# A change to a kernel

A Trainium2 kernel in raw Bass. Each change is traced through the code before it is run; then its result is given, and at the end why.

## The inputs

From the reference program:

~~~python
D_MODEL = 1024
BATCH = 1
SEQ = 1024
DEPTH = 1
N_META = 16
EPS = 1e-6
POOL_WINDOWS = (2, 4, 8, 16)
N_POOL_GROUPS = 4
D_POOL = D_MODEL // 2
POOL_GROUP = D_POOL // N_POOL_GROUPS
N_HEADS = 8
D_LAT = D_MODEL // 8
N_IDX_HEADS = 8
D_IDX = 32
INDEX_SCALE = (N_IDX_HEADS ** -0.5) * (D_IDX ** -0.5)
ATTN_SCALE = D_LAT ** -0.5
Q_BLOCK = 128
TOP_K_MAX = 256
D_CONV = D_MODEL // 2
CONV_WIDTH = 3
N_BRANCH = 3
D_FF = -(-8 * D_MODEL // (3 * 256)) * 256
SPLITS = (D_POOL, N_HEADS * D_LAT, D_LAT, N_IDX_HEADS * D_IDX, D_IDX,
          N_IDX_HEADS, D_CONV, D_CONV, D_CONV, N_BRANCH * D_MODEL)
N_IN = sum(SPLITS)
MEM_LEN = 256
HEAD_DIM = 64
CHUNK = 128
A_GROUPS = 4
A_WIDTH = D_MODEL // 2
A_GROUP_W = A_WIDTH // A_GROUPS
SWA_HEADS = 4
SWA_KV_HEADS = 2
SWA_WIDTH = SWA_HEADS * HEAD_DIM
SWA_KV_WIDTH = SWA_KV_HEADS * HEAD_DIM
WINDOW = 128
MEM_HEADS = 4
MEM_WIDTH = MEM_HEADS * HEAD_DIM
MIX_WIDTH = A_WIDTH + SWA_WIDTH + MEM_WIDTH
N_BUCKETS = 32
NEG = -1e30
def setup_inputs(seed=0):
    out = dict(first_inputs(seed))
    for name, value in second_inputs(seed + 1).items():
        if name != "x":
            out[name + "_2"] = value
    return out
def setup_inputs(seed=0):
    import zlib
    import numpy as np
    out = dict(_drawn_inputs(seed))
    spreads = {}
    factors = {'b_gate': 8.0,
     'kv_norm_g': 3.459,
     'mem_norm_g_2': 8.0,
     'v_norm_g_2': 17.576,
     'v_norm_b_2': 41.808,
     'attn_sinks_2': 129.772,
     'b_spatial_2': 5.51,
     'rel_bias_2': 28.044}
    for name, (base, spread) in spreads.items():
        noise = np.random.default_rng([zlib.crc32(name.encode()), seed]).standard_normal(out[name].shape)
        drawn = base * np.exp(spread * noise) if base else spread * noise
        out[name] = __import__('jax').numpy.asarray(drawn.astype(out[name].dtype))
    for name, factor in factors.items():
        out[name] = (out[name] * factor).astype(out[name].dtype)
    return out
~~~

## The kernel

This version passes the check below. Parts that the changes do not touch are left out, as marked.

~~~python
from contextlib import ExitStack
import numpy as np
import concourse.bass as bass
from concourse import mybir
ALU = mybir.AluOpType
ACT = mybir.ActivationFunctionType
F32 = mybir.dt.float32
F32R = mybir.dt.float32r
P = 128
D = 1024
KD = D // P
S = 1024
META = 16
T = S + META
# ... lines 15 to 22 left out
NB = S // P
# ... lines 24 to 80 left out
def second_plan():
# ... lines 82 to 103 left out
    for k in range(KD):
        panel(("wout", k), 2 * NB if k == KD - 1 else 0)
# ... lines 106 to 120 left out
def build(nc, I, out, scratch):
# ... lines 122 to 165 left out
    with ExitStack() as ctx:
# ... lines 167 to 174 left out
        x_hi = place("x_hi", [P, KD, T], F32R)
        x_lo = place("x_lo", [P, KD, T], F32R)
# ... lines 177 to 180 left out
        SC_AT = [sum(block_keys(a) for a in range(b)) for b in range(NB + 1)]
        score = place("score", [P, SC_AT[NB]], F32)
# ... lines 183 to 193 left out
        w_tok = place("w_tok", [P, NB, 8], F32)
# ... lines 195 to 216 left out
        osum = place("osum", [P, 3, NB], F32)
# ... lines 218 to 278 left out
        def xb(low, prod, k):
# ... lines 280 to 282 left out
            return (x_lo if low else x_hi)[:, m + k, t0:t0 + BANK]
# ... lines 284 to 298 left out
        def sr(low, s):
            k = s % SLOTS
            if s >= 5 * HJ - 1:
                return (x_lo if low else x_hi)[:, k, BANK:S]
            return x_hi[:, k, 0:BANK] if not low else x_lo[:, k, 0:BANK] if k < 4 else x_hi[:, k + 2, 0:BANK]
# ... lines 304 to 309 left out
        RS = 1152 + 2 * KD * T * 4 + 6 * KD * P * 4
# ... lines 311 to 313 left out
        vln_lo = place("vln_lo", [P, NB, BANK], F32R, RA + 16 * S)
        vd_hi = place("vd_hi", [P, NB, 2, P], F32R, RA)
        vd_lo = place("vd_lo", [P, NB, 2, P], F32R, RA + 8 * S)
        kd_hi = place("kd_hi", [P, 2, S], F32R, RA + 16 * S)
        kd_lo = place("kd_lo", [P, 2, S], F32R, RA + 24 * S)
        wy = place("wy", [P, NB, BANK], F32, RA)
        mem_junk = place("mem_junk", [P, 2, D], F32, W_RAW + 16 * S)
        av_s = place("av_s", [P, 4, S], F32, RB)
        vln_hi = place("vln_hi", [P, NB, BANK], F32R, RB + 16 * S)
# ... lines 323 to 326 left out
        x2_tok = place("x2_tok", [P, NB, D], F32, RB)
        yz = place("yz", [P, KD, S], F32, RS)
# ... lines 329 to 359 left out
        ps = ctx.enter_context(nc.psum_tensor("ps", [P, 8, BANK], F32))
# ... lines 361 to 381 left out
        trans_full, pthi_done, ptlo_done, pv_step = sem("trans_full"), sem("pthi_done"), sem("ptlo_done"), sem("pv_step")
# ... lines 383 to 397 left out
        pvg_done = sem("pvg_done")
# ... lines 399 to 405 left out
        SCORES = [(b, k0 + ch * w, w, hg) for b in range(NB) for k0, nch, w in pieces(b) for ch in range(nch) for hg in range(2)]
# ... lines 407 to 415 left out
        GROUPS = [(b, g) for b in range(NB) for g in range(2)]
# ... lines 417 to 458 left out
        mqhi_done, MQHI_0 = qhi_done, NB
# ... lines 460 to 489 left out
        yloa_done, YLOA_0 = mlo_done, 2 * KD
        vlnlo_done, VLNLO_0 = pooled_done, 4
        kdlo_done, KDLO_0 = brlo_done, 12
        ylob_done, YLOB_0 = qlo_done, NB
# ... lines 494 to 516 left out
        UNITS2 = [(b, kind) for b in range(NB) for kind in range(2)]
        def key_chunks(n):
            return [1] if n == 0 else [0, 1]
        TURN_AT = {t: i for i, t in enumerate((n, kc) for n in range(len(UNITS2)) for kc in key_chunks(n))}
# ... lines 521 to 610 left out
        def _(sp):
# ... lines 612 to 779 left out
            for key in PANELS2[6:]:
# ... lines 781 to 785 left out
                if key == ("wout", 2):
                    for n in range(4):
                        sp.wait_ge(x2_store[n], 32)
                    sp.wait_ge(lg_full, LG_0 + len(UNITS2))
# ... lines 790 to 792 left out
                    sp.wait_ge(pv_full, PV_0 + len(UNITS2))
                    sp.dma_start(fg_row[:, :], I["final_g"].partition_broadcast(P)).then_inc(x2_load, 16)
            for b in range(NB):
# ... lines 796 to 801 left out
        def _(pe):
# ... lines 803 to 860 left out
            def first_tile(kind, j, group, between=None):
# ... lines 862 to 865 left out
                for k in range(KD):
                    for i, (w, r) in enumerate(((w_hi, x_hi), (w_hi, x_lo), (w_lo, x_hi))):
# ... lines 868 to 881 left out
            for m in range(2):
                product(("qi", m), x_hi, x_lo, REAL)
# ... lines 884 to 889 left out
            for r in range(NB):
# ... lines 891 to 904 left out
            def scored_product(kind, m, chunks):
# ... lines 906 to 908 left out
                product((kind, m), x_hi, x_lo, chunks, behind=behind)
# ... lines 910 to 929 left out
            for m in range(KD):
                product(("g0", m), x_hi, x_lo, REAL)
# ... lines 932 to 934 left out
            for m in range(4):
                product(("cc", m), x_hi, x_lo, FULL)
                product(("cu", m), x_hi, x_lo, FULL)
                product(("cb", m), x_hi, x_lo, REAL)
            for m in range(KD):
                product(("g2", m), x_hi, x_lo, REAL)
# ... lines 941 to 957 left out
            def dense(i, parts=(0, 1)):
# ... lines 959 to 975 left out
                for k in [k for part in parts for k in range(4 * part, 4 * part + 4)]:
                    for e, (w, r) in enumerate(((w_hi, x_hi), (w_hi, x_lo), (w_lo, x_hi))):
# ... lines 978 to 1029 left out
            for m in range(KD):
                product(("wb1", m), x_hi, x_lo, [(BANK, BANK)])
# ... lines 1032 to 1039 left out
            for h in range(2):
                for m in range(KD):
                    product(("wo%d" % h, m), x_hi, x_lo, [HALF[h]], ready=KD * h if m == 0 else None)
# ... lines 1043 to 1160 left out
            def panel2(key):
                for j, (t0, w) in enumerate(HALF):
                    linear(key, j, x_hi, x_lo, t0, w)
# ... lines 1164 to 1170 left out
            def both_panels(j, t0):
# ... lines 1172 to 1175 left out
                for k in range(KD):
                    pe.wait_ge(nlo_odd if k % 2 else nlo_even, 4 * j + k // 2 + 1)
                    for m in range(2):
                        for i, (wt, r) in enumerate(((w_hi, x_hi), (w_hi, x_lo), (w_lo, x_hi))):
# ... lines 1180 to 1186 left out
            linear(("au", 0), 0, x_hi, x_lo, 0, BANK)
# ... lines 1188 to 1203 left out
            linear(("au", 1), 0, x_hi, x_lo, 0, BANK)
# ... lines 1205 to 1225 left out
            for m in range(4):
                linear(("av", m), 0, x_hi, x_lo, 0, BANK, (lambda: turn_values(2 * m - 1)) if m else None)
                linear(("av", m), 1, x_hi, x_lo, BANK, BANK)
                turn_values(2 * m)
            linear(("au", 2), 0, x_hi, x_lo, 0, BANK, lambda: turn_values(7))
# ... lines 1231 to 1234 left out
            linear(("au", 2), 1, x_hi, x_lo, BANK, BANK)
            spatial(0)
            linear(("au", 3), 0, x_hi, x_lo, 0, BANK)
            spatial(1)
            spatial(2)
            linear(("au", 3), 1, x_hi, x_lo, BANK, BANK)
            spatial(3)
            spatial(4)
            linear(("sk", 0), 0, x_hi, x_lo, 0, BANK)
            spatial(5)
            spatial(6)
            linear(("sk", 0), 1, x_hi, x_lo, BANK, BANK)
            spatial(7)
            panel2(("sv", 0))
            pe.wait_ge(svf_done, SVF_0 + 2)
            for n in range(2):
                b = upper(("svt", n))
                for c in range(4):
                    mm = pe.transpose(ps[:, b, P * c:P * c + P], sv_f[:, BANK * n + P * c:BANK * n + P * c + P], ident[:, :])
                mm.then_inc(up_full, 1)
            for kind in ("sq", "mq"):
                for m in range(2):
                    panel2((kind, m))
            for m in range(4, 8):
                panel2(("z", m))
            pe.wait_ge(sqlo_done, SQLO_0 + 4)
            pe.wait_ge(mqlo_done, MQLO_0 + 4)
            pe.wait_ge(kdlo_done, KDLO_0 + 1)
            pe.wait_ge(mklo_done, MKLO_0 + 2)
            pe.wait_ge(svlo_done, SVLO_0 + 4)
            pe.wait_ge(sp_sum, SPSUM_0 + 8)
            pe.wait_ge(mvtlo_done, MVTLO_0 + 1)
            def logits2(n):
                blk, kind = UNITS2[n]
                if n >= 1:
                    pe.wait_ge(e2_done, E2_0 + 4 * n)
                q_parts, k_parts = ((mq_hi, mq_lo), (mk_hi, mk_lo)) if kind else ((sq_hi, sq_lo), (kd_hi, kd_lo))
                a, z = (0, MEM) if kind else (P * max(blk - 1, 0), P * blk + P)
                for c, (i, (x, y)), u in [(c, e, u) for c in range(2) for e in enumerate(((0, 0), (0, 1), (1, 0))) for u in range(2)]:
                        r0, h = DH * u, 2 * c + u
                        o = 2 * P * c + 2 * P - (z - a)
                        mm = pe.matmul(ps[:, 4 + h % 2, o:o + z - a], q_parts[x][r0:r0 + DH, c, P * blk:P * blk + P],
                                       k_parts[y][r0:r0 + DH, c, a:z], start=i == 0, stop=i == 2)
                mm.then_inc(lg_full, 1)
            def turn2(n):
                pe.wait_ge(pn_done, PN_0 + 4 * n + 4)
                for kc in key_chunks(n):
                    if n >= 1 and (n - 1, kc) in TURN_AT:
                        pe.wait_ge(p2lo_done, P2LO_0 + TURN_AT[n - 1, kc] + 1)
                    for h in range(4):
                        mm = pe.transpose(ps[:, 6 + kc, P * h:P * h + P], p_s[:, n % 2, 2 * (h % 2) + h // 2, P * kc:P * kc + P], ident[:, :])
                    mm.then_inc(pt_full, 1)
            def values2(n):
                blk, kind = UNITS2[n]
                if n >= 1:
                    pe.wait_ge(pvg_done, 2 * n)
                pe.wait_ge(p2lo_done, P2LO_0 + TURN_AT[n, 1] + 1)
                for c in range(2):
                    chunks = key_chunks(n)
                    for kc in chunks:
                        if kind:
                            v_hi, v_lo = mv_hi[:, kc, P * c:P * c + P], mv_lo[:, kc, P * c:P * c + P]
                        else:
                            v_hi, v_lo = vd_hi[:, blk - 1 + kc, c, :], vd_lo[:, blk - 1 + kc, c, :]
                        for i, (a, r) in enumerate(((v_hi, p2_hi), (v_hi, p2_lo), (v_lo, p2_hi))):
                            mm = pe.matmul(ps[:, 3, 2 * P * c:2 * P * c + 2 * P], a, r[:, kc, 2 * P * c:2 * P * c + 2 * P],
                                           start=kc == chunks[0] and i == 0, stop=kc == chunks[-1] and i == 2)
                mm.then_inc(pv_full, 1)
            logits2(0)
            for n in range(len(UNITS2)):
                if n + 1 < len(UNITS2):
                    logits2(n + 1)
                turn2(n)
                linear(("z", n // 4), n % 4, x_hi, x_lo, 2 * P * (n % 4), 2 * P)
                values2(n)
            def out_step(half, k, b):
                hi, lo = out_weights(k)
                for i, (y, w) in enumerate(((x_hi, hi), (x_lo, hi), (x_hi, lo))):
                    mm = pe.matmul(ps[:, b, :], y[:, k, P * b:P * b + P], w[:, half * BANK:half * BANK + BANK],
                                   start=k == 0 and i == 0, stop=k == KD - 1 and i == 2)
                return mm
            for k in range(KD):
                pe.wait_ge(wlo_done, AT2["wout", k] + 1)
                pe.wait_ge(ylob_done if k % 2 else yloa_done, (YLOB_0 if k % 2 else YLOA_0) + k // 2 + 1)
                for b in range(NB):
                    mm = out_step(0, k, b)
                    if k == KD - 1:
                        mm.then_inc(lin_full, 1)
            for b in range(NB):
                pe.wait_ge(wy_done, WY_0 + b + 1)
                for k in range(KD):
                    mm = out_step(1, k, b)
                mm.then_inc(lin_full, 1)
        @block.scalar
        def _(act):
            def split(p):
                if p >= PB2 + len(PANELS2):
                    return
                act.wait_ge(raw_load[p % 2], 16 * (p // 2 + 1))
                if p >= 2:
                    act.wait_ge(lin_full, through(p - 2))
                act.copy(w_hi[:, p % 2, 0:width(p)], w_raw[:, p % 2, 0:width(p)]).then_inc(whi_done, 1)
            def split_behind(key):
                split(PANEL_AT[key] + 2)
            def tile(key, j):
                act.wait_ge(lin_full, TILE_AT[key, j] + 1)
                return tile_bank(key, j)
            for name, row in VEC.items():
                n = int(np.prod(I[name].shape)) // P
                a = I[name]
                a = a.rearrange("(n p) -> n p", p=P) if len(a.shape) == 1 else (
                    a[0].rearrange("(n p) -> n p", p=P) if len(a.shape) == 2 else a[0].rearrange("t (n p) -> (t n) p", p=P))
                act.dma_start(vec_rows[row:row + n, :], a).then_inc(vec_load, 16)
            act.wait_ge(vec_full, 1)
            act.copy(vec[:, :], ps[:, 7, 0:rows]).then_inc(vec_ready, 1)
            def squared(r):
                k = tile_rows(r)
                act.wait_ge(x_load[r], 32 if r == 0 else 16)
                if r >= 2:
                    act.wait_ge(sq_done, r - 1)
                act.activation(junk[0:k, r % 2, :], x_tok[0:k, r, :], ACT.Square, accum_out=ss[0:k, r:r + 1]).then_inc(sq_done, 1)
            for gi, (t0, tiles, w) in enumerate(XGROUPS):
                for r in tiles:
                    squared(r)
                if gi == 1:
                    for c in range(4):
                        act.wait_ge(xr_full, KD + c + 1)
                        act.copy(xt_f[:, c, BANK:2 * BANK], ps[:, c, :]).then_inc(xr_act, 1)
                k = tile_rows(tiles[0])
                act.wait_ge(inv_done, gi + 1)
                act.activation(rstd[0:k, tiles[0]:tiles[-1] + 1], rstd[0:k, tiles[0]:tiles[-1] + 1], ACT.Sqrt).then_inc(rt_done, 1)
            act.wait_ge(xr_full, 2 * KD + 1)
            act.copy(xt_f[:, :, 2 * BANK:T], ps[:, 3, 0:P].rearrange("p (c t) -> p c t", t=META)).then_inc(xr_act, 1)
            split(0)
            split(1)
            act.wait_ge(vec_ready, 1)
            n = 0
            for t0, tiles, w in XGROUPS:
                for c in range(KD):
                    act.wait_ge(xt_full, n + 1)
                    act.activation(x_hi[:, c, t0:t0 + w], ps[:, 4 + n % 4, 0:w], ACT.Copy, scale=v("norm1_g", c)).then_inc(xhi_done, 1)
                    n += 1
            for j, (t0, w) in enumerate(FULL):
                b = tile(("c", 0), j)
                act.activation(c_sq[:, t0:t0 + w], ps[:, b, 0:w], ACT.Square).then_inc(csq_done, 1)
                act.copy(c_raw[:, t0:t0 + w], ps[:, b, 0:w]).then_inc(craw_done, 1)
            split_behind(("c", 0))
            for j, (t0, w) in enumerate(FULL):
                b = tile(("kw", 0), j)
                real = max(t0, META)
                act.copy(w_row[32:40, real - META:t0 + w - META], ps[32:40, b, real - t0:w])
                act.copy(ki_f[0:32, t0:t0 + w], ps[0:32, b, 0:w]).then_inc(kif_done, 1)
            split_behind(("kw", 0))
            for m in range(2):
                for j, (t0, w) in enumerate(HALF):
                    b = tile(("qi", m), j)
                    act.copy(qi_hi[:, m, t0:t0 + w], ps[:, b, 0:w]).then_inc(qihi_done, 1)
                split_behind(("qi", m))
            act.wait_ge(ki_copies, 48)
            act.copy(ki_hi[:, :], ki_f[:, :]).then_inc(kihi_done, 1)
            b = tile(("wtok", 0), 0)
            act.mul(w_tok[:, :, :], ps[:, b, 0:64].rearrange("p (r h) -> p r h", h=8), IDX_SCALE).then_inc(wtok_done, 1)
            def rectified(kind, m, j, half):
                for n in scores_behind(kind, m, j, half):
                    w = SCORES[n][2]
                    for r in range(4):
                        act.wait_ge(pair_full, n + 1)
                        if n:
# ... lines 1403 to 1533 left out
            for g, (blk, hg) in enumerate(GROUPS):
# ... lines 1535 to 1556 left out
                if hg == 0 and blk + 2 < NB:
# ... lines 1558 to 1771 left out
            def u_tile(m, j):
                t0, w = HALF[j]
                b = tile2(("au", m), j)
                act.activation(yz[:, m, t0:t0 + w], ps[:, b, :], ACT.Gelu_apprx_tanh).then_inc(au_done, 1)
# ... lines 1776 to 1866 left out
            for m in range(4, 8):
                for j, (t0, w) in enumerate(HALF):
                    b = tile2(("z", m), j)
                    act.activation(yz[:, m, t0:t0 + w], ps[:, b, :], ACT.Silu).then_inc(zs_done, 1)
                behind2(("z", m))
            def exps2(n):
                blk, kind = UNITS2[n]
# ... lines 1874 to 1884 left out
            for n in range(len(UNITS2)):
# ... lines 1886 to 1890 left out
                if n + 1 < len(UNITS2):
# ... lines 1892 to 1902 left out
            def y_high(m):
                act.wait_ge(zt_done, min(2 * m + 2, NB))
                if m >= 4:
                    act.wait_ge(pvg_done, 2 * len(UNITS2))
                act.copy(x_hi[:, m, 0:S], yz[:, m, :]).then_inc(yhi_done, 1)
            def out_high(k):
                p = AT2["wout", k]
                act.wait_ge(raw_load[p % 2], 16 * (p // 2 + 1))
                if k < 4:
                    act.wait_ge(lg_full, LG_0 + len(UNITS2))
                else:
                    act.wait_ge(yloa_done, YLOA_0 + (2 if k < 6 else 4))
                    act.wait_ge(ylob_done, YLOB_0 + (2 if k < 6 else 4))
# ... lines 1916 to 1926 left out
            for b in range(NB):
                act.wait_ge(lin_full, TICK2[("wout", KD - 1), b] + 1)
                act.copy(wy[:, b, :], ps[:, b, :]).then_inc(wy_done, 1)
            for b in range(NB):
# ... lines 1931 to 1934 left out
            for b in range(NB):
                act.wait_ge(lin_full, TICK2[("wout", KD - 1), NB + b] + 1)
                if b < 2:
                    act.wait_ge(wysq_done, WYSQ_0 + NB - 1 + b)
# ... lines 1939 to 1944 left out
        def _(dve):
# ... lines 1946 to 1965 left out
            for t0, tiles, w in XGROUPS:
                for c in range(KD):
                    dve.wait_ge(xhi_done, n + 1)
                    dve.scalar_tensor_tensor(out=x_lo[:, c, t0:t0 + w], in0=ps[:, 4 + n % 4, 0:w], scalar=v("norm1_g", c),
# ... lines 1970 to 2081 left out
            def attended(c):
                dve.wait_ge(ofhi_done, OFHI_0 + c + 1)
                dve.tensor_tensor(x_lo[:, c, 0:BANK], o_f[:, c, :], x_hi[:, c, 0:BANK], ALU.subtract).then_inc(oflo_odd, 1)
# ... lines 2085 to 2089 left out
            for g, (blk, hg) in enumerate(GROUPS):
# ... lines 2091 to 2103 left out
                if blk >= 4:
                    dve.wait_ge(ohi_done, g + 1)
                    dve.tensor_tensor(x_lo[:, 4 * hg:4 * hg + 4, P * blk:P * blk + P],
# ... lines 2107 to 2112 left out
            def mixed_low(j, m):
                dve.wait_ge(mhi_done, KD * j + m + 1)
                dve.tensor_tensor(x_lo[:, m, half(j)], mh[j][:, m, :], x_hi[:, m, half(j)], ALU.subtract).then_inc(mlo_done, 1)
# ... lines 2116 to 2275 left out
            def normed_low(q):
                m, (t0, w) = q % KD, HALF[q // KD]
                dve.wait_ge(nhi_done, q + 1)
                dve.tensor_tensor(x_lo[:, m, t0:t0 + w], normed_tile(q), x_hi[:, m, t0:t0 + w], ALU.subtract).then_inc(nlo_odd, 1)
# ... lines 2280 to 2482 left out
            dve.wait_ge(vlnlo_done, VLNLO_0 + NB)
            for n in range(8):
                g, h = n // 2, n % 2
                dve.wait_ge(au_done, AU_0 + AU_FOR[g])
                dve.wait_ge(up_full, UP_0 + UP_AT["sp", n] + 1)
                if n >= 2:
                    dve.wait_ge(sp_done, SP_0 + n - 1)
                t = vn_s[:, n % 2, :].rearrange("p (b t) -> p b t", b=4)
                dve.tensor_tensor(t, ps[:, ub(("sp", n)), :].rearrange("p (b t) -> p b t", b=4),
                                  bsp[:, g, :].unsqueeze(1).broadcast_to([P, 4, P]), ALU.add).then_inc(sp_sum, 1)
                dve.wait_ge(sp_sum, SPSUM_0 + n + 1)
                dve.tensor_tensor(yz[:, g, BANK * h:BANK * h + BANK], yz[:, g, BANK * h:BANK * h + BANK], vn_s[:, n % 2, :], ALU.mult).then_inc(sp_done, 1)
            for n in range(2):
                for u in range(2):
                    dve.wait_ge(svhi_done, SVHI_0 + 2 * n + 2)
                    o = vd_hi[:, 4 * n:4 * n + 4, :, DH * u:DH * u + DH]
                    dve.tensor_tensor(vd_lo[:, 4 * n:4 * n + 4, :, DH * u:DH * u + DH],
                                      ps[:, ub(("svt", n)), :].rearrange("p (b c d) -> p b c d", b=4, c=2), o, ALU.subtract).then_inc(svlo_done, 1)
            for kind, hi, lo, hi_done, before, lo_done in (("sq", sq_hi, sq_lo, sqhi_done, SQHI_0, sqlo_done), ("mq", mq_hi, mq_lo, mqhi_done, MQHI_0, mqlo_done)):
                for m in range(2):
                    for j, (t0, w) in enumerate(HALF):
                        dve.wait_ge(hi_done, before + 2 * m + j + 1)
                        dve.tensor_tensor(lo[:, m, t0:t0 + w], ps[:, lb((kind, m), j), :], hi[:, m, t0:t0 + w], ALU.subtract).then_inc(lo_done, 1)
            dve.wait_ge(bias_done, BIAS_0 + 2)
            dve.wait_ge(sink_done, 1)
            MX = 3 * NB
            def maxima(n):
                blk, kind = UNITS2[n]
                s_ = n % 2
                k0 = P if n == 0 else 0
                first = MX + 4 * (n // 2) + (3 if kind else 0)
                dve.wait_ge(lg_full, LG_0 + n + 1)
                lg = ps[:, 4:6, :].rearrange("p u (c k) -> p (u c) k", c=2)
                if kind:
                    dve.tensor_reduce(mx2[:, s_, :], lg, mybir.AxisListType.X, ALU.max).then_inc(mx_step, 1)
                    dve.wait_ge(mx_step, first + 1)
                    dve.tensor_scalar(nm2[:, s_, :], mx2[:, s_, :], -(DH ** -0.5), None, ALU.mult).then_inc(nm2_done, 1)
                    return
                if n >= 2:
                    dve.wait_ge(pt_full, TURN_AT[n - 2, 1] + 1)
                dve.scalar_tensor_tensor(out=p_s[:, s_, :, k0:2 * P], in0=lg[:, :, k0:2 * P], scalar=DH ** -0.5, in1=bias[:, :, k0:2 * P],
                                         op0=ALU.mult, op1=ALU.add).then_inc(mx_step, 1)
                dve.wait_ge(mx_step, first + 1)
                dve.tensor_reduce(mx2[:, s_, :], p_s[:, s_, :, k0:2 * P], mybir.AxisListType.X, ALU.max).then_inc(mx_step, 1)
                dve.wait_ge(mx_step, first + 2)
                dve.tensor_tensor(mx2[:, s_, :], mx2[:, s_, :], sink[:, :], ALU.max).then_inc(mx_step, 1)
                dve.wait_ge(mx_step, first + 3)
                dve.tensor_tensor(se2[:, s_, :], sink[:, :], mx2[:, s_, :], ALU.subtract).then_inc(mx_step2, 1)
                dve.tensor_scalar(nm2[:, s_, :], mx2[:, s_, :], -1.0, None, ALU.mult).then_inc(nm2_done, 1)
            def normed(n):
                blk, kind = UNITS2[n]
                s_ = n % 2
                k0 = P if n == 0 else 0
                dve.wait_ge(e2_done, E2_0 + 4 * n + 4)
                if not kind:
                    dve.wait_ge(b_done, blk + 1)
                    dve.tensor_tensor(rs2[:, s_, :], rs2[:, s_, :], se2[:, s_, :], ALU.add).then_inc(pn_step, 1)
                    dve.wait_ge(pn_step, 3 * blk + 1)
                dve.reciprocal(rs2[:, s_, :], rs2[:, s_, :]).then_inc(pn_step, 1)
                dve.wait_ge(pn_step, 3 * blk + 2 + kind)
                for h in range(4):
                    dve.tensor_scalar(p_s[:, s_, h, k0:2 * P], p_s[:, s_, h, k0:2 * P], rs2[:, s_, h:h + 1], None, ALU.mult).then_inc(pn_done, 1)
            maxima(0)
            normed(0)
            dve.wait_ge(zs_done, ZS_0 + 8)
            for n, (blk, kind) in enumerate(UNITS2):
                if n + 1 < len(UNITS2):
                    maxima(n + 1)
                for kc in key_chunks(n):
                    t = TURN_AT[n, kc]
                    dve.wait_ge(p2hi_done, P2HI_0 + t + 1)
                    if n >= 1:
                        dve.wait_ge(pv_full, PV_0 + n)
                    dve.tensor_tensor(p2_lo[:, kc, :], ps[:, 6 + kc, :], p2_hi[:, kc, :], ALU.subtract).then_inc(p2lo_done, 1)
                if n + 1 < len(UNITS2):
                    normed(n + 1)
                if n % 2:
                    m, t0 = n // 4, BANK * (n // 2 % 2)
                    dve.wait_ge(zg_done, n // 2 + 1)
                    dve.tensor_tensor(yz[:, m, t0:t0 + BANK], yz[:, m, t0:t0 + BANK], z_s[:, :], ALU.mult).then_inc(zt_done, 1)
                dve.wait_ge(pv_full, PV_0 + n + 1)
                o = ps[:, 3, :].rearrange("p (c u t) -> p c u t", c=2, u=2)
# ... lines 2565 to 2571 stand in the diff
            for b in range(NB):
                dve.wait_ge(ysq_done, YSQ_0 + b + 1)
                dve.wait_ge(wysq_done, WYSQ_0 + b + 1)
                dve.tensor_tensor(osum[:, 2, b:b + 1], osum[:, 0, b:b + 1], osum[:, 1, b:b + 1], ALU.add).then_inc(os_step, 1)
                dve.wait_ge(os_step, 3 * b + 1)
                dve.tensor_scalar(osum[:, 2, b:b + 1], osum[:, 2, b:b + 1], 1.0 / D, EPS, ALU.mult, ALU.add).then_inc(os_step, 1)
                dve.wait_ge(os_step, 3 * b + 2)
                dve.reciprocal(osum[:, 2, b:b + 1], osum[:, 2, b:b + 1]).then_inc(os_step, 1)
                dve.wait_ge(osrt_done, b + 1)
                if b >= 4:
                    dve.wait_ge(o_store[b % 4], 16)
                dve.scalar_tensor_tensor(out=o_s[b % 4][:, 0:BANK], in0=wy[:, b, :], scalar=osum[:, 2, b:b + 1], in1=pg[:, 0:BANK],
                                         op0=ALU.mult, op1=ALU.mult).then_inc(on_done, 1)
                dve.scalar_tensor_tensor(out=o_s[b % 4][:, BANK:D], in0=ps[:, b, :], scalar=osum[:, 2, b:b + 1], in1=pg[:, BANK:D],
                                         op0=ALU.mult, op1=ALU.mult).then_inc(on_done, 1)
                dve.wait_ge(on_done, 2 * b + 2)
                dve.wait_ge(x2g_done, X2G_0 + b + 1)
                dve.tensor_tensor(o_s[b % 4][:, BANK:D], o_s[b % 4][:, BANK:D], x2_tok[:, b, BANK:D], ALU.add).then_inc(oa_done, 1)
        @block.gpsimd
        def _(pool):
            pool.memset(ident[:, :], 0.0).then_inc(const_ready, 1)
            pool.memset(ones[:, :], 1.0).then_inc(const_ready, 1)
            pool.memset(causal[:, :], 0.0).then_inc(const_ready, 1)
            pool.memset(anti[:, :], 0.0).then_inc(rb_const, 1)
            pool.memset(relb[:, :], 0.0).then_inc(rb_const, 1)
            pool.wait_ge(const_ready, 3)
            pool.affine_select(out=ident[:, :], in_=ident[:, :], compare_op=ALU.not_equal, fill=1.0, base=0,
                               pattern=[[-1, P]], channel_multiplier=1).then_inc(const_ready, 1)
            pool.affine_select(out=causal[:, :], in_=causal[:, :], compare_op=ALU.is_ge, fill=FILL, base=0,
                               pattern=[[-1, P]], channel_multiplier=1).then_inc(const_ready, 1)
            pool.wait_ge(rb_const, 2)
            pool.affine_select(out=anti[:, :], in_=anti[:, :], compare_op=ALU.not_equal, fill=1.0, base=1 - P,
                               pattern=[[1, P]], channel_multiplier=1).then_inc(rb_const, 1)
            def split(p):
                if p >= PB2 + len(PANELS2):
                    return
                pool.wait_ge(whi_done, p + 1)
                n = width(p)
                pool.tensor_tensor(w_lo[:, p % 2, 0:n], w_raw[:, p % 2, 0:n], w_hi[:, p % 2, 0:n], ALU.subtract).then_inc(wlo_done, 1)
            def split_behind(key):
                split(PANEL_AT[key] + 2)
            split(0)
            split(1)
            split_behind(("c", 0))
            split_behind(("kw", 0))
            split_behind(("qi", 0))
            split_behind(("qi", 1))
            def sums(g):
                pool.wait_ge(u_done, 3 * (g + 1))
                if g >= 1:
                    pool.wait_ge(pooled_done, g)
                src, shift = u_s[:, g % 2], 1
                for i in range(g + 1):
                    dst, lead = sum_s[:, i % 2], 2 * shift - 1
                    if i:
                        pool.wait_ge(pool_step, SUMS_AT[g] + i)
                    pool.tensor_tensor(dst[:, lead:T], src[:, lead:T], src[:, lead - shift:T - shift], ALU.add).then_inc(pool_step, 1)
                    src, shift = dst, 2 * shift
            def less_itself(g):
                mean = sum_s[:, (g + 1) % 2, 0:S]
                pool.wait_ge(pool_step, SUMS_AT[g] + g + 1)
                pool.tensor_scalar(mean, sum_s[:, g % 2, META:T], 1.0 / 2 ** (g + 1), None, ALU.mult).then_inc(pool_step, 1)
                pool.wait_ge(pool_step, SUMS_AT[g] + g + 2)
                pool.tensor_tensor(mean, mean, u_s[:, g % 2, META:T], ALU.subtract).then_inc(pool_sub, 1)
            def pooled_parts(g):
                mean = sum_s[:, (g + 1) % 2, 0:S]
                if g == 1:
                    pool.wait_ge(cn_done, 1)
                if g == 2:
                    pool.wait_ge(cklo_done, 3)
                    pool.wait_ge(clo_done, 1)
                pool.wait_ge(pool_sub, g + 1)
                pool.tensor_copy(pool_hi[:, g, :], mean).then_inc(pool_step, 1)
                pool.wait_ge(pool_step, SUMS_AT[g] + g + 3)
                pool.tensor_tensor(pool_lo[:, g, :], mean, pool_hi[:, g, :], ALU.subtract).then_inc(pooled_done, 1)
            SUMS_AT = [sum(g + 3 for g in range(n)) for n in range(4)]
            split_behind(("u", 0))
            sums(0)
            less_itself(0)
            split_behind(("u", 1))
# ... lines 2652 to 2717 left out
            def attended(c):
                pool.wait_ge(ofhi_done, OFHI_0 + c + 1)
                pool.tensor_tensor(x_lo[:, c, 0:BANK], o_f[:, c, :], x_hi[:, c, 0:BANK], ALU.subtract).then_inc(oflo_even, 1)
# ... lines 2721 to 2725 left out
            for g, (blk, hg) in enumerate(GROUPS):
# ... lines 2727 to 2735 left out
                if hg == 0 and blk + 2 < NB:
# ... lines 2737 to 2745 left out
            def normed_low(q):
                m, (t0, w) = q % KD, HALF[q // KD]
                pool.wait_ge(nhi_done, q + 1)
                pool.tensor_tensor(x_lo[:, m, t0:t0 + w], normed_tile(q), x_hi[:, m, t0:t0 + w], ALU.subtract).then_inc(nlo_even, 1)
# ... lines 2750 to 2827 left out
                        down_combined(n // 2)
                    if i == 5:
                        pool.wait_ge(sil_done, silu(n, 1))
                        pool.tensor_tensor(a[1][:, :], a[1][:, :], g1[0][:, :], ALU.mult).then_inc(am_done, 1)
                    if i == 6:
                        pool.wait_ge(po_done, po(n, 5))
                        pool.tensor_tensor(a[0][:, :], a[0][:, :], g0[0][:, :], ALU.mult).then_inc(am_done, 1)
            def with_residual(p, pieces):
                for f in pieces:
                    m, h = FINAL[4 * (p - 3) + f]
                    pool.wait_ge(h_load, H_LOAD_0 + 16 * KD)
                    if p == 3:
                        pool.wait_ge(ev_done, f + 1)
                    else:
                        pool.wait_ge(dn_done, (0 if p == 6 else 4) + f + 1)
                    src = {3: d1[:, f, :], 4: d4[f], 5: d4[f], 6: d2[:, f, :]}[p]
                    pool.tensor_tensor(mix[:, m, half(h)], mix[:, m, half(h)], src, ALU.add).then_inc(pre_done, 1)
            def final_sums(z):
                if z in (0, 8):
                    return
                m, h = FINAL[z]
                pool.wait_ge(sq2_done, 2 * z + 2)
                if added(z) > 1:
                    pool.wait_ge(acc2b_done, added(z) - 1)
                pool.tensor_tensor(acc2[1][h][:, :], acc2[1][h][:, :], n_sq2[1][:, z % 2, :], ALU.add).then_inc(acc2b_done, 1)
            for s in range(STEPS):
                p, j = s // HJ, s % HJ
                block_low(M2 + s + SLOTS)
                inner_low(s + SLOTS)
                if p == 2 and j in (2, 3):
                    with_residual(3, (2 * j - 4, 2 * j - 3))
                if p == 2 and 5 <= j < 9:
                    with_residual(6, (j - 5,))
                if p == 3 and 1 <= j < 5:
                    with_residual(4, (j - 1,))
                if s == 3 * HJ + 10:
                    pool.wait_ge(c2_load, 7 * 16)
                    pool.affine_select(out=w_sp[:, :, :], in_=w_sp[:, :, :], compare_op=ALU.is_ge, fill=0.0, base=0,
                                       pattern=[[0, 4], [-1, P]], channel_multiplier=1).then_inc(wsp_done, 1)
                if p == 4 and 2 <= j < 6:
                    final_sums(j - 2)
                if p == 4 and 6 <= j < 10:
                    with_residual(5, (j - 6,))
                if p == 5 and 1 <= j < 5:
                    final_sums(3 + j)
                if p == 6 and j in (3, 5, 7):
                    final_sums(9 + (3, 5, 7).index(j))
                if s - NORMED_AT in (2, 4, 6, 8):
                    normed_low(s - NORMED_AT - 2)
                if s in SPLIT_STEPS:
                    split(AT2[PANELS2[SPLIT_STEPS.index(s)]])
            for q in range(KD, 2 * KD, 2):
                normed_low(q)
            for m in range(2):
                behind2(("au", m))
            for n in range(4):
                pool.wait_ge(x2_store[n], 32)
            def ln_low(n):
                m, h = n // 2, n % 2
                pool.wait_ge(vlnhi_done, VLNHI_0 + n + 1)
                o = (slice(None), slice(4 * h, 4 * h + 4), slice(P * m, P * m + P))
                pool.tensor_tensor(vln_lo[o], vn_s[:, n % 2, :].rearrange("p (b c) -> p b c", b=4), vln_hi[o], ALU.subtract).then_inc(vlnlo_done, 1)
            for m in range(4):
                if m:
                    ln_low(2 * m - 2)
                behind2(("av", m))
                if m:
                    ln_low(2 * m - 1)
            ln_low(6)
            behind2(("au", 2))
            ln_low(7)
            behind2(("au", 3))
            behind2(("sk", 0))
            behind2(("sv", 0))
            for kind in ("sq", "mq"):
                for m in range(2):
                    behind2((kind, m))
            pool.wait_ge(kdhi_done, KDHI_0 + 1)
            pool.tensor_tensor(kd_lo[:, :, :], kd_f[:, :, :], kd_hi[:, :, :], ALU.subtract).then_inc(kdlo_done, 1)
            for m in (4, 5, 6, 7, 0, 1, 2, 3):
# ... lines 2908 to 2918 stand in the diff
            out_low(3)
            y_low(5)
            y_low(7)
            for k in range(4, KD):
                out_low(k)
            for b in range(NB):
                pool.wait_ge(x2_load, 32)
                pool.tensor_tensor(x2_tok[:, b, :], x2_tok[:, b, :], fg_row[:, :], ALU.mult).then_inc(x2g_done, 1)
            for b in range(NB):
                pool.wait_ge(x2g_done, X2G_0 + b + 1)
                pool.wait_ge(on_done, 2 * b + 1)
                pool.tensor_tensor(o_s[b % 4][:, 0:BANK], o_s[b % 4][:, 0:BANK], x2_tok[:, b, 0:BANK], ALU.add).then_inc(ob_done, 1)
_INS = ["x", "meta", "norm1_g", "w_in", "b_gate", "pool_w", "pool_scale", "w_a", "kv_norm_g", "w_b", "conv_w", "w_c", "w_o",
        "norm2_g", "w_gate_up", "w_down", "final_g", "mem_2", "pre_norm_g_2", "post_norm_g_2", "mem_norm_g_2",
        "w_in_2", "w_mem_kv_2", "v_norm_g_2", "v_norm_b_2", "w_spatial_2", "b_spatial_2", "attn_sinks_2", "rel_bias_2", "w_out_2"]
def kernel(**inputs):
    import concourse.bacc as bacc
    from concourse.bass_utils import run_bass_kernel_spmd
    nc = bacc.Bacc("TRN2", target_bir_lowering=False, num_devices=1, dynamic_dma_scratch_size=1024)
    arrays, I = {}, {}
    for name in _INS:
        a = np.ascontiguousarray(inputs[name])
        arrays[f"in_{name}"] = a
        I[name] = nc.dram_tensor(f"in_{name}", a.shape, mybir.dt.from_np(a.dtype), kind="ExternalInput").ap()
    arrays["in_bucket_table"] = bucket_table()
    I["bucket_table"] = nc.dram_tensor("in_bucket_table", (64, SWA_SPAN), F32, kind="ExternalInput").ap()
    out = nc.dram_tensor("out_0", (1, S, D), F32, kind="ExternalOutput").ap()
    scratch = {name: nc.dram_tensor(f"{name}_scratch", (KD, P, S), F32, kind="Internal").ap() for name in ("q", "g1")}
    scratch["h"] = nc.dram_tensor("h_scratch", (KD, P, S), F32, kind="Internal").ap()
    scratch["xt"] = nc.dram_tensor("xt_scratch", (KD, P, T), F32, kind="Internal").ap()
    scratch["as"] = nc.dram_tensor("as_scratch", (7, FC // 2, P, BANK), F32, kind="Internal").ap()
    scratch["wt"] = nc.dram_tensor("wt_scratch", (4, FC // 2, P, BANK), F32, kind="Internal").ap()
    scratch["x2"] = nc.dram_tensor("x2_scratch", (S, D), F32, kind="Internal").ap()
    scratch["rb"] = nc.dram_tensor("rb_scratch", (4, SWA_SPAN), F32, kind="Internal").ap()
    build(nc, I, out, scratch)
    return run_bass_kernel_spmd(nc, [arrays], core_ids=[0]).results[0]["out_0"]
~~~

## The check

Each version is built for the chip and then run in the instruction-level simulator with its race detector on. The run must end, and the outputs must be finite and agree with the reference within bounds. A version can fail by a data race, a semaphore race, a deadlock, NaN or inf, wrong values, a read of memory that it has not written, or a refusal by the build. The simulator fills memory that was never written with NaN and refuses most reads of bytes that still belong to an earlier tile. The race detector takes semaphore waits and drains, with what follows from them, as order. Queue order serves between TensorE's matmuls and transposes, except in the row-tile case below; on another engine it does not order a compute instruction's write after an earlier compute instruction's read, whatever the distance. It also counts as data races, when nothing orders them, two engines on one PSUM bank and 32-partition quadrant, reads included; two matmuls from different row tiles of one tiling mode into one bank and quadrant; and two Pool instructions in which different Q7 cores both read or both write the same 16 partitions, the cores being counted from each operand's start partition. A wait on an engine's compute instruction covers its earlier compute instructions. Most reads of SBUF or PSUM bytes last written under another tensor's name are refused, padding included.

## Change 1, to the kernel above

~~~diff
--- before.py
+++ after.py
@@ -2565,7 +2565,8 @@
                 for u in range(2):
                     y = yz[DH * u:DH * u + DH, 4 + 2 * kind:6 + 2 * kind, P * blk:P * blk + P]
                     dve.tensor_tensor(y, y, o[DH * u:DH * u + DH, :, u, :], ALU.mult).then_inc(pvg_done, 1)
-            for m in range(0, KD, 2):
+            dve.wait_ge(yloa_done, YLOA_0 + 1)
+            for m in range(2, KD, 2):
                 dve.wait_ge(yhi_done, YHI_0 + m + 1)
                 dve.tensor_tensor(x_lo[:, m, 0:S], yz[:, m, :], x_hi[:, m, 0:S], ALU.subtract).then_inc(yloa_done, 1)
             dve.wait_ge(pg_load, 16)
@@ -2908,11 +2909,12 @@
                 behind2(("z", m))
             def y_low(m):
                 pool.wait_ge(yhi_done, YHI_0 + m + 1)
-                pool.tensor_tensor(x_lo[:, m, 0:S], yz[:, m, :], x_hi[:, m, 0:S], ALU.subtract).then_inc(ylob_done, 1)
+                pool.tensor_tensor(x_lo[:, m, 0:S], yz[:, m, :], x_hi[:, m, 0:S], ALU.subtract).then_inc(ylob_done if m else yloa_done, 1)
             def out_low(k):
                 p = AT2["wout", k]
                 pool.wait_ge(whi_done, p + 1)
                 pool.tensor_tensor(out_weights(k)[1], w_raw[:, p % 2, :], out_weights(k)[0], ALU.subtract).then_inc(wlo_done, 1)
+            y_low(0)
             y_low(1)
             out_low(2)
             y_low(3)
~~~

### Trace

1. The diff, hunk by hunk.
 - DVE tail: the loop over `m` becomes 2, 4, 6, and `dve.wait_ge(yloa_done, YLOA_0 + 1)` precedes it. Buffers: `x_lo[:, m, 0:S]`, `yz`, `x_hi`. Semaphores: `yloa_done`, `yhi_done`.
 - Pool `y_low`: the increment goes to `ylob_done if m else yloa_done`.
 - Pool sequence: `y_low(0)` is added before `y_low(1)`, writing `x_lo[:, 0, 0:S]`.

2. Semaphore values. `yloa_done, YLOA_0 = mlo_done, 2 * KD`, so the base is 16, made by DVE's `mixed_low` for j=0,1 and m=0..7. The new order is Pool m=0 → 17, then DVE m=2 → 18, m=4 → 19, m=6 → 20. Four increments remain. For `ylob_done`, base `YLOB_0 = NB` = 8, calls 1, 3, 5, 7 give 9 to 12; `y_low(0)` adds nothing there.

3. Can two engines' increments meet one wait? DVE cannot issue m=2 until the value is 17, and only Pool supplies the 17th. So 18 always follows 17. Could Pool's increment precede a `mixed_low` increment? Pool first waits `yhi_done >= YHI_0 + 1`; ACT's `y_high(0)` waits `zt_done >= 2`; DVE makes that increment in the units loop, after all sixteen `mixed_low` calls in its stream. A wait on the later DVE instruction covers them. The suspicion closes on this chain.

4. PE readers. `pe.wait_ge(ylob_done if k % 2 else yloa_done, ... + k // 2 + 1)`: k=0 wants 17 (Pool m=0), k=2 wants 18 (DVE m=2, after its wait for Pool), k=4 wants 19, k=6 wants 20 (DVE m=6). Odd k=1 wants 9 and k=7 wants 12, from Pool as before. Each count names the slice that PE then reads.

5. Is yz[:, 0, :] complete when Pool reads it? DVE multiplies by `z_s` at n=1 (m=0, t0=0) and n=3 (m=0, t0=512), so `zt_done` reaches 2 with both halves done. ACT waits for that and copies to `x_hi[:, 0, 0:S]`; its increment releases Pool. Both inputs are therefore written, under their own names. Middle trip: DVE m=4 waits `YHI_0 + 5`, and `y_high(4)` also waits for all `pvg_done`. Last: m=6 waits `YHI_0 + 7`.

6. Does the write of `x_lo[:, 0]` overtake PE's last z matmuls, which read `x_lo`? `y_high` overwrites `x_hi`, read by the same z matmuls, and `zt_done >= 2` alone is too early for that. ACT's z loop stands before `y_high`; its tile lines and the calls of `y_high` are left out. The printed DVE loop does wait `zg_done` for all eight z pairs before its tail. Pool's ordering comes through ACT's queue position and `yhi_done`, the same handoff on which `y_low(1)` rests with its wait of `YHI_0 + 2`. No printed line puts `y_high(0)` before ACT's z tiles.

7. Reuse of yz by the output weights. `out_high(4)` waits `yloa_done` 18 and `ylob_done` 10: that covers m=0 through DVE's wait, m=2, m=1 and m=3. `out_high(6)` waits 20 and 12, covering all eight readers. Pool's `out_low` waits `whi_done` from ACT, so it follows. Moving one read from DVE to Pool leaves none uncovered.

8. Is there a cycle? DVE stands at 17 after its units loop. Pool reaches `y_low(0)` after `behind2` of z 3, which needs ACT's split and loads for the second out panel, and then needs `y_high(0)`. That needs only `zt_done` 2, already made. DVE's remaining `yloa` work feeds `out_high(4)` onward and PE's k=2, both later than Pool's first out-phase step in the printed order. The new wait closes no loop on printed lines.

9. Legality on Pool: three SBUF operands, 128 partitions from start 0, one fp32 and one F32R source and an F32R output as for the odd slices. The Trainium skill's GPSIMD reference gives each core its own 16 partitions in ordinary elementwise work, so `y_low(0)` and `y_low(1)` keep each core on its own rows, and they write different slices. PSUM is not touched; no space is added.

10. Weighing: the riskiest new access is Pool's write of `x_lo[:, 0]` under a semaphore shared with DVE. The wait for 17 before DVE's m=2 and the `yhi_done` chain close it. The arithmetic is the same subtraction. What remains open is the left-out ACT call order. The forecast is a pass.

Verdict before the run: it passes the check (chance of passing: 90 in 100).

### Result

The version failed with a data race.

~~~text
PsumBankConflict: PSUM bank conflict (core 0): PE WRITE(ps) and the earlier DVE READ(ps) both use PSUM bank 3, partitions 0-31, and nothing orders them: the earlier instruction is DVE instruction #2511 and engine PE is only synchronized with DVE instructions through #2509.
Prior Instruction I-21627 : DVE TensorTensor wait:S[pv_step]>=104 out=[dt.float32@yz_197_set+7040:[[8192, 64], [1024, 2], [1, 128]]] in=[dt.float32@yz_197_set+7040:[[8192, 64], [1024, 2], [1, 128]], dt.float32@ps_set+1536:[[4096, 64], [256, 2], [1, 128]]] op=AluOpType.mult  update:S[pvg_done]++1
Current Instruction I-13340 :  PE Matmult out=[dt.float32@ps_set+1536:[[4096, 128], [1, 512]]] in=[dt.float32r@w_hi_52_set+1024:[[2048, 128], [1, 512]], dt.float32r@x_hi_49_set+384:[[8320, 128], [1, 128]]] start_tensor_calc=True stop_tensor_calc=False tile_size=(128, 128) tile_position=(0, 0) 
~~~

## Trying a fix

PE's matmul writes `ps` bank 3 while DVE #2511 may still read it. Offset 384 in `x_hi` is k=0, b=3, so PE is in `out_step(0, 0, 3)`. DVE's offset 7040 in `yz` is 6 * 1024 + 7 * 128, the `pvg_done` multiply of blk 7, kind 1, u=0. Before the change, PE's k=0 wait counted DVE's m=0 subtraction, which follows both multiplies in DVE's queue. Moving that increment to Pool's `y_low(0)` broke this: Pool waits only for `y_high(0)`, which wants `zt_done` 2. Step 4 checked slices, not the bank. #2509 is likely the last `p2_lo` subtraction, for which `values2` waits. PE needs both last multiplies before its first output write; a wait on `pvg_done` there leaves `y_low(0)` on Pool.

~~~diff
--- before.py
+++ after.py
@@ -1314,4 +1314,5 @@
                                    start=k == 0 and i == 0, stop=k == KD - 1 and i == 2)
                 return mm
+            pe.wait_ge(pvg_done, 2 * len(UNITS2))
             for k in range(KD):
                 pe.wait_ge(wlo_done, AT2["wout", k] + 1)
~~~

Two increments in each of sixteen units bring `pvg_done` to 32, the count that `y_high` already awaits from m=4 on. The wait covers both bank 3 reads and every earlier DVE read of banks 4 to 7. DVE makes these increments before its new `yloa_done` wait, so no cycle forms, and no space is added. The remaining risk is a second fault behind the first, in ACT's left-out call order; `y_low(1)` already relies on that order. Chance of passing: 91 in 100.

The patched version passed the check.

The run confirms the repair: the wait for 32 orders PE's bank 3 write after both last multiplies, and no second fault shows. It was not run on a chip. Of the cause, "PE needs both last multiplies before its first output write" is too strong: only the b = 3 write needs them. So the patch over-orders: k = 0's b = 0 to 2 wait for those multiplies too, as they did before the change. Pool keeps `y_low(0)`.

## Why change 1 failed

The rule is the check's: two engines on one PSUM bank and quadrant need an order, reads included. Formerly the order came from DVE's queue position: the m = 0 subtraction stood after the units loop, and a wait on an engine's compute instruction covers its earlier compute instructions. PE's own `values2(15)` waits for `pvg_done` 30 only. The Trainium skill's PSUM page says that a TensorE write meeting a VectorE read there raises `PSUM_COLLISION`, so on a chip the result can be wrong when the two overlap. It can also be wrong without a collision: the b = 3 write covers all of bank 3, so a write that lands first leaves DVE to multiply by output sums in place of unit 15's values. Neither was run on a chip.

The trace in hindsight. Step 4's counts are right, but it took `pe.wait_ge(ylob_done if k % 2 else yloa_done, ...)` as a guard on the `x_lo` slice alone and stopped at "Each count names the slice that PE then reads".

Listing the banks of `mm = pe.matmul(ps[:, b, :], ...)` beside `o = ps[:, 3, :]` and `pe.wait_ge(pvg_done, 2 * n)` would have shown that nothing on PE's path to its b = 3 write asks for 32. The patched version asks for it before the loop.

Step 9's "PSUM is not touched" holds for the Pool instruction but missed PSUM ordering that rested on the moved increment. Step 6 asked about PE's reads of `x_lo`, not PE's next PSUM write. Step 10 is false where it calls Pool's write of `x_lo[:, 0]` the riskiest access and leaves only the ACT call order open. The counts in steps 2 and 3 are right.

To carry over. When a semaphore increment moves to another engine, list what the old producer had issued before it that conflicts with a waiter's later instructions, PSUM reads included, and check that each is still ordered, by another wait of the waiter or through what the new producer itself waits for.
